# A change to a kernel

A Trainium2 kernel in Tile. Each change is traced through the code before it is run; then its result is given, and at the end why.

## The inputs

From the reference program:

~~~python
D_MODEL = 1024
BATCH = 1
SEQ = 512
DEPTH = 2
GRID_W = 64
CTX_LEN = 256
HEAD_DIM = 64
N_Q_HEADS = 8
N_KV_HEADS = 2
Q_PER_KV = N_Q_HEADS // N_KV_HEADS
ATTN_WIDTH = N_Q_HEADS * HEAD_DIM
KV_WIDTH = N_KV_HEADS * HEAD_DIM
WINDOW = 128
BLOCK = 128
ROPE_BASE = 10000.0
POOL_WINDOWS = (2, 4, 8, 16)
POOL_GROUP = 64
POOL_WIDTH = POOL_GROUP * len(POOL_WINDOWS)
CONV_WIDTH = 256
CONV_K = 31
N_BRANCH = 3
SPLIT_POOL = POOL_WIDTH
SPLIT_Q = SPLIT_POOL + ATTN_WIDTH
SPLIT_K = SPLIT_Q + KV_WIDTH
SPLIT_V = SPLIT_K + KV_WIDTH
SPLIT_CONV = SPLIT_V + 2 * CONV_WIDTH
IN_WIDTH = SPLIT_CONV + N_BRANCH * D_MODEL
D_FF = 4 * D_MODEL
ALPHA = (2 * DEPTH) ** 0.25
BETA = (8 * DEPTH) ** -0.25
LN_EPS = 1e-5
NEG = -1e30
kernel_name = "hybrid_pool_swa_conformer_deepnorm_dit"
_drawn_inputs = setup_inputs
def setup_inputs(seed: int = 0) -> dict:
    key = jax.random.key(seed)
    ks = jax.random.split(key, 32)
    f = jnp.float32
    D = D_MODEL
    def nrm(k, shape, s):
        return jax.random.normal(k, shape, f) * s
    return {
        "x": nrm(ks[0], (BATCH, SEQ, D), 1.0),
        "c": nrm(ks[1], (BATCH, D), 1.0),
        "ctx": nrm(ks[2], (BATCH, CTX_LEN, D), 1.0),
        "c_ctx": nrm(ks[3], (D,), 1.0),
        "w_mod": nrm(ks[4], (DEPTH, D, 6 * D), 0.5 * D ** -0.5),
        "b_mod": nrm(ks[5], (DEPTH, 6 * D), 0.02),
        "w_in": nrm(ks[6], (DEPTH, D, IN_WIDTH), D ** -0.5),
        "b_in": nrm(ks[7], (DEPTH, IN_WIDTH), 0.02),
        "pool_w": nrm(ks[8], (DEPTH, len(POOL_WINDOWS), POOL_GROUP, POOL_GROUP), POOL_GROUP ** -0.5),
        "pool_scale": 1.0 + nrm(ks[9], (DEPTH, POOL_WIDTH), 0.02),
        "w_pool_out": nrm(ks[10], (DEPTH, POOL_WIDTH, D), POOL_WIDTH ** -0.5),
        "attn_sink": nrm(ks[11], (DEPTH, N_Q_HEADS), 0.5),
        "w_attn_out": nrm(ks[12], (DEPTH, ATTN_WIDTH, D), ATTN_WIDTH ** -0.5),
        "conv_w": nrm(ks[13], (DEPTH, CONV_K, CONV_WIDTH), CONV_K ** -0.5),
        "conv_b": nrm(ks[14], (DEPTH, CONV_WIDTH), 0.02),
        "conv_ln_g": 1.0 + nrm(ks[15], (DEPTH, CONV_WIDTH), 0.02),
        "conv_ln_b": nrm(ks[16], (DEPTH, CONV_WIDTH), 0.02),
        "w_conv_out": nrm(ks[17], (DEPTH, CONV_WIDTH, D), CONV_WIDTH ** -0.5),
        "w_out": nrm(ks[18], (DEPTH, D, D), BETA * D ** -0.5),
        "ln1_g": 1.0 + nrm(ks[19], (DEPTH, D), 0.02),
        "ln1_b": nrm(ks[20], (DEPTH, D), 0.02),
        "w_mlp1": nrm(ks[21], (DEPTH, D, D_FF), D ** -0.5),
        "b_mlp1": nrm(ks[22], (DEPTH, D_FF), 0.02),
        "w_mlp2": nrm(ks[23], (DEPTH, D_FF, D), BETA * D_FF ** -0.5),
        "b_mlp2": nrm(ks[24], (DEPTH, D), 0.02),
        "ln2_g": 1.0 + nrm(ks[25], (DEPTH, D), 0.02),
        "ln2_b": nrm(ks[26], (DEPTH, D), 0.02),
    }
def setup_inputs(seed=0):
    import zlib
    import numpy as np
    out = dict(_drawn_inputs(seed))
    spreads = {}
    factors = {'ctx': 8.0,
     'c_ctx': 4.197,
     'b_mod': 3.352,
     'b_in': 8.0,
     'pool_scale': 8.0,
     'attn_sink': 8.0,
     'w_attn_out': 2.76,
     'conv_b': 8.0,
     'conv_ln_g': 8.0,
     'conv_ln_b': 8.0,
     'b_mlp1': 8.0,
     'b_mlp2': 8.0}
    for name, (base, spread) in spreads.items():
        noise = np.random.default_rng([zlib.crc32(name.encode()), seed]).standard_normal(out[name].shape)
        drawn = base * np.exp(spread * noise) if base else spread * noise
        out[name] = __import__('jax').numpy.asarray(drawn.astype(out[name].dtype))
    for name, factor in factors.items():
        out[name] = (out[name] * factor).astype(out[name].dtype)
    return out
~~~

## The kernel

This version passes the check below. Parts that the changes do not touch are left out, as marked.

~~~python
import heapq
from contextlib import ExitStack
import numpy as np
import concourse.bass as bass
import concourse.tile as tile
from concourse import mybir
from concourse._compat import with_exitstack
F32 = mybir.dt.float32
F32R = mybir.dt.float32r
AF = mybir.ActivationFunctionType
ALU = mybir.AluOpType
AX = mybir.AxisListType
PSUM = bass.MemoryType.PSUM
DRAM = bass.MemoryType.DRAM
P = 128
D = 1024
KD = D // P
TL, TC = 512, 256
TA = TL + TC
DEPTH = 2
NH, NKV, HD = 8, 2, 64
SCALE = HD ** -0.5
ALPHA = (2 * DEPTH) ** 0.25
EPS = 1e-5
NEG = -1e30
CK = 31
HALO = CK // 2
PADP = 8
RW = TL + 2 * PADP
RB = 5
NIN = 36
NF = 32
GRP = 4
NGRP = NF // GRP
NRING = 7
W_S = 3500
W_S3 = 12000
W_PT = 5000
W_CN = 10000
W_PV = 1800
NEXTRA = (4, 6)
W_CHAIN = ((51000, 33000, 45000, 45000, 45000, 45000),
           (30000, 42000, 30000, 30000),
           (35000, 35000, 35000, 35000, 80000, 60000))
ON_I0 = "G"
ON_I1 = "GV"
W_MOD = 13000
NST = 3
XTB = 6
WMB = 10
E_A = 100
E_B = 30
W_PP = 2800
W_PC = 0
MODV = (0, 2)
POST = 3
TAIL = 0
TAIL3 = 3
ON_L = "GV"
ON_C = "G"
MODVC = ()
W_VAL = 9000
EV_MOD = 3500
W_CONV0 = 145000
W_QR = 35000
W_PU = 10000
W_CT = 3000
EV_CONV = 2400
T_POOL, T_Q, T_K, T_V, T_A, T_B, T_G = 0, 2, 6, 7, 8, 10, 12
T_PRE = (T_A, T_B, T_A + 1, T_B + 1, T_POOL)
POOL_W = (2, 4, 8, 16)
SHUF = [(i + 16) % 32 for i in range(32)]
@with_exitstack
def backbone(ctx: ExitStack, tc: tile.TileContext, I: dict, out: bass.AP):
    nc = tc.nc
    V, S, G, T = nc.vector, nc.scalar, nc.gpsimd, nc.tensor
    cst = ctx.enter_context(tc.tile_pool(name="cst", bufs=1))
    ab = ctx.enter_context(tc.tile_pool(name="ab", bufs=1))
    dram = ctx.enter_context(tc.tile_pool(name="dram", bufs=1, space=DRAM))
    psa = ctx.enter_context(tc.tile_pool(name="psa", bufs=2, space=PSUM))
    cnt = {"n": 0}
    def uid(s):
        cnt["n"] += 1
        return f"{s}_{cnt['n']}"
    def bank(pool=None):
        return (pool or psa).tile([P, 512], F32, tag="ps", name=uid("ps"))
    def load(pool, ap, tag, **kw):
        t = pool.tile(list(ap.shape), F32, tag=tag, name=uid(tag), **kw)
        nc.sync.dma_start(out=t, in_=ap)
        return t
    ident = load(cst, I["ident"], "ident")
    idr = cst.tile([P, P], F32R, tag="idr", name="idr")
    V.tensor_copy(idr, ident)
    mhalf = cst.tile([P, 8], F32, tag="mhalf", name="mhalf")
    V.memset(mhalf, -0.5)
    unit = cst.tile([P, 2, 32], F32, tag="unit", name="unit")
# ... lines 97 to 99 left out
    sc = cst.tile([P, KD, 32], F32, tag="sc", name="sc")
    AB = [
        [ab.tile([P, KD, TA], F32R, tag=f"{n}{h}", name=f"act{n}{h}") for h in "hl"]
        for n in "ab"
    ]
    wp = ctx.enter_context(tc.tile_pool(name="wp", bufs=NRING))
    ring = {"n": 0, "lo": 0, "extra": None, "size": NRING, "on": "GGV", "early": 0}
    def raw():
        return wp.tile([P, 512], F32, tag="raw", name=uid("raw"), bufs=5)
    def weight_unit(ap):
        with tc.high_priority(ring["early"]):
            return weight_parts(ap)
    def weight_parts(ap):
        r = raw()
        nc.sync.dma_start(out=r, in_=ap)
        pool = wp if ring["n"] % ring["size"] < NRING else ring["extra"]
        ring["n"] += 1
        wh = pool.tile([P, 512], F32R, tag="wh", name=uid("wh"))
        wl = pool.tile([P, 512], F32R, tag="wl", name=uid("wl"))
        S.copy(wh, r)
        ring["lo"] += 1
        e = V if ring["on"][ring["lo"] % len(ring["on"])] == "V" else G
        e.tensor_tensor(out=wl, in0=r, in1=wh[:].bitcast(F32), op=ALU.subtract)
        return wh, wl
    def weight_a(ap):
        u = [weight_unit(ap[:, c:c + 512]) for c in range(0, ap.shape[1], 512)]
        def at(hl, k):
            return u[k // 4][hl][:, (k % 4) * P:(k % 4 + 1) * P]
        return at
    def mm_a_steps(w, x, ks, outs, w0=0, start=True, stop=True):
        for ps, sl in outs:
            for n, k in enumerate(ks):
                first, last = n == 0, n == len(ks) - 1
                for hl, xi in ((0, 0), (0, 1), (1, 0)):
                    T.matmul(ps, w(hl, w0 + n), x[xi][:, k, sl],
                             start=(start and first and hl == 0 and xi == 0),
                             stop=(stop and last and hl == 1))
                yield 3 * (sl.stop - sl.start)
    def mm_b_steps(ps, x, k0, n, tsl, w, cs=slice(0, 512)):
        for k in range(n):
            wh, wl = w[k][0][:, cs], w[k][1][:, cs]
            T.matmul(ps, x[0][:, k0 + k, tsl], wh, start=(k == 0), stop=False)
            T.matmul(ps, x[0][:, k0 + k, tsl], wl, start=False, stop=False)
            T.matmul(ps, x[1][:, k0 + k, tsl], wh, start=False, stop=(k == n - 1))
            yield 3 * (cs.stop - cs.start)
    modT = {}
    grow = {}
    def mod_steps(i, s, c0, n, chunk, psum=None, ps=None, row=None):
        q = n // 4
        ps = bank(psum) if ps is None else ps
        for k in range(KD):
            for j in range(4):
                if j == 0 or (j * q) % w.shape[-1] == 0:
                    w = chunk()
                    c = c0 + j * q
                    nc.sync.dma_start(out=w, in_=I["wmod"][i, s, k, :, c:c + w.shape[-1]])
                o = (j * q) % w.shape[-1]
                T.matmul(ps[32 * j:32 * j + 32, :q], sc[:, k, :], w[:, o:o + q],
                         start=(k == 0), stop=(k == KD - 1))
                if w.shape[-1] == q and j < 3:
                    yield
            yield
        mod_finish(i, s, c0, n, ps, row)
        yield
    def mod_sums_steps(i, s, chunk, psum):
        rows = 2 if i == 0 or s < 2 else 1
        acc = [chunk() for _ in range(rows)]
        for k in range(KD):
            w = chunk()
            nc.sync.dma_start(out=w, in_=I["wmod"][i, s, k])
            for r in range(rows):
                for h in range(2):
                    o, x = (t[:, h * 512:(h + 1) * 512] for t in (acc[r], w))
                    if k == 0:
                        V.tensor_scalar(out=o, in0=x, scalar1=sc[:, k, r:r + 1], scalar2=None, op0=ALU.mult)
                    else:
                        V.scalar_tensor_tensor(out=o, in0=x, scalar=sc[:, k, r:r + 1], in1=o,
                                               op0=ALU.mult, op1=ALU.add)
            yield
        ps = bank(psum)
        for r in range(rows):
            for j in range(4):
                T.matmul(ps[32 * j:32 * j + 32, :256], unit[:, r, :], acc[r][:, j * 256:(j + 1) * 256],
                         start=(r == 0), stop=(r == rows - 1))
        yield
        mod_finish(i, s, 0, D, ps, None)
        yield
    def mod_finish(i, s, c0, n, ps, row):
        q = n // 4
        if row is None:
            row = cst.tile([P, 256], F32, tag="row", name=uid("row"))
            nc.sync.dma_start(out=row, in_=I["bmod"][i, s])
        V.tensor_add(row, ps[:, :q], row)
        if s in (2, 5):
            V.tensor_scalar(out=row, in0=row, scalar1=(0.5 if s == 2 else 1.0) / ALPHA, scalar2=None,
                            op0=ALU.mult)
            d = dram.tile([2, D], F32, tag=f"g{i}{s}", name=uid("gd"))
            for j in range(4):
                nc.sync.dma_start(out=d[:, j * q:(j + 1) * q], in_=row[32 * j:32 * j + 2, :])
            grow[i, s] = d
        else:
# ... lines 201 to 203 left out
            if (i, s) not in modT:
                modT[i, s] = cst.tile([P, 2, KD], F32, tag=f"mT{i % 2}{s}", name=uid("mT"))
# ... lines 206 to 211 left out
    LS, CS = slice(0, TL), slice(TL, TA)
    def split(hi, lo, src, eh, el):
        if eh is S:
            S.copy(hi, src)
        else:
            eh.tensor_copy(hi, src)
        el.tensor_tensor(out=lo, in0=src, in1=hi.bitcast(F32), op=ALU.subtract)
    def stats(pool, n):
        return pool.tile([P, n, 6], F32, tag=f"st{n}", name=uid("st"), bufs=8 if n < 4 else 1)
    def ln_finish(pool, st, eps=EPS):
        mv = pool.tile([P, 2], F32, tag="mv", name=uid("mv"), bufs=6)
        V.bn_aggr(mv, st)
        rs = pool.tile([P, 3], F32, tag="rs", name=uid("rs"), bufs=6)
        V.tensor_scalar(out=rs[:, 0:1], in0=mv[:, 1:2], scalar1=eps, scalar2=None, op0=ALU.add)
        G.tensor_tensor(out=rs[:, 1:2], in0=rs[:, 0:1], in1=mhalf[:, 0:1], op=ALU.pow)
        V.scalar_tensor_tensor(out=rs[:, 2:3], in0=mv[:, 0:1], scalar=-1.0, in1=rs[:, 1:2],
                               op0=ALU.mult, op1=ALU.mult)
        return mv[:, 0:1], rs[:, 1:2], rs[:, 2:3]
    def ln_stats(pool, xt):
        st = stats(pool, 2)
        for h in range(2):
            V.bn_stats(st[:, h, :], xt[:, h * 512:(h + 1) * 512])
        return ln_finish(pool, st)
    def normalise(h, xt, nt, ln):
        mu, rs, nmr = ln
        if h == 0:
            V.tensor_scalar(out=nt, in0=xt, scalar1=mu, scalar2=rs, op0=ALU.subtract, op1=ALU.mult)
        else:
            S.activation(nt, xt, AF.Identity, bias=nmr, scale=rs)
    def modulate(pool, h, nt, i, s, st, dst, tt, onv):
        sh, scl = modT[i, s][:, st, :], modT[i, s + 1][:, st, :]
        ps = bank()
        for k in range(4):
            T.transpose(ps[:, k * P:(k + 1) * P], nt[:, k * P:(k + 1) * P], ident)
        hf = pool.tile([P, 4, P], F32, tag="hf", name=uid("hf"), bufs=2)
# ... lines 247 to 255 left out
        sl = (slice(None), slice(4 * h, 4 * h + 4), slice(tt * P, (tt + 1) * P))
        split(dst[0][sl], dst[1][sl], hf[:, :, :], S, G)
    def glu(pool, scratch, j, ps_a, ps_b, b_in, st):
        n = TL if st == 0 else TC
        sg = scratch("sgb")
        S.activation(sg[:, :n], ps_b, AF.Sigmoid, bias=b_in[:, T_B + j:T_B + j + 1])
        gl = pool.tile([P, n + 2 * HALO], F32, tag=f"gl{st}", name=uid("gl"), bufs=2)
        G.memset(gl[:, 0:HALO], 0.0)
        G.memset(gl[:, HALO + n:], 0.0)
        mid = gl[:, HALO:HALO + n]
        S.activation(mid, ps_a, AF.Identity, bias=b_in[:, T_A + j:T_A + j + 1])
        G.tensor_tensor(out=mid, in0=mid, in1=sg[:, :n], op=ALU.mult)
        return gl
    def conv_steps(pool, banks, cvec, gls, st, accs):
        n = TL if st == 0 else TC
        for j in range(2):
            gl, run = gls[j, st], banks(j)[:, :n]
            acc = pool.tile([P, n], F32, tag=f"ca{st}", name=uid("ca"), bufs=2)
# ... lines 274 to 315 left out
    def pool_branch(scratch, j, ps, b_in, inv, st, dst):
# ... lines 317 to 351 left out
        sl = (slice(None), 4 + j, slice(base, base + n))
        split(dst[0][sl], dst[1][sl], d[:, :], V, G)
    def rope(sh, qf, cs):
        V.stream_shuffle(out=sh, in_=qf[:, LS], mask=SHUF)
        G.tensor_tensor(out=sh, in0=sh, in1=cs[:, 1, :], op=ALU.mult)
        V.tensor_mul(qf[:, LS], qf[:, LS], cs[:, 0, :])
        V.tensor_add(qf[:, LS], qf[:, LS], sh)
    def softmax_pv(pp, pss, g, Pt, vtiles, negm, sums, V_, sink, dst, qsl):
        es = pp.tile([P, 4], F32, tag="es", name=uid("es"), bufs=2)
# ... lines 361 to 371 left out
        def transposes(ns):
            big = pss.tile([P, 1024], F32, tag="S", name=uid("pt"))
            for n in ns:
                pt = big[:, (n % 2) * 512:(n % 2 + 1) * 512]
                for a in range(4):
                    T.transpose(pt[:, a * P:(a + 1) * P], Pt[a][:, n * P:(n + 1) * P], ident)
                pts.append(pt)
# ... lines 379 to 381 left out
        for n0 in range(0, nt, 2):
# ... lines 383 to 385 left out
            for n in ns:
                ph = pp.tile([P, 512], F32R, tag="pth", name=uid("pth"), bufs=2)
                pl = pp.tile([P, 512], F32R, tag="ptl", name=uid("ptl"), bufs=2)
# ... lines 389 to 397 left out
        t1 = pp.tile([P, 512], F32R, tag="pth", name=uid("pth"), bufs=2)[0:64, :].bitcast(F32)
        t1 = t1.rearrange("p (a q) -> p a q", a=4)
        S.copy(t1, po[64:128, :].rearrange("p (a q) -> p a q", a=4))
        ot = pp.tile([P, 2, P], F32, tag="ot", name=uid("ot"), bufs=1)
# ... lines 402 to 404 left out
        sl = (slice(None), slice(4 + 2 * g, 6 + 2 * g), qsl)
        split(dst[0][sl], dst[1][sl], ot[:, :, :], V, G)
    def attn_ctx(pp, pss, g, nb, Q, KH, KL, V_, nsink, sink, dst):
        qsl = slice(TL + nb * P, TL + (nb + 1) * P)
        s = pss.tile([P, 1024], F32, tag="S", name=uid("S"))
# ... lines 410 to 414 left out
        negm = pp.tile([P, 4], F32, tag="ngm", name=uid("ngm"), bufs=3)
        mx = pp.tile([P, 4], F32, tag="mx", name=uid("mx"), bufs=3)
        V.tensor_reduce(out=mx, in_=s.rearrange("p (a k) -> p a k", a=4), axis=AX.X, op=ALU.max)
        V.scalar_tensor_tensor(out=negm, in0=mx, scalar=-SCALE, in1=nsink[:, 4 * g:4 * g + 4],
                               op0=ALU.mult, op1=ALU.min)
        sums = pp.tile([P, 4], F32, tag="sums", name=uid("sums"), bufs=3)
        Pt = []
        for a in range(4):
            p = pp.tile([P, 640], F32, tag="P", name=uid("P"), bufs=8)
# ... lines 424 to 428 left out
    def attn_lat(pp, pss, g, n, Q, KH, KL, V_, nsink, sink, dst, masks):
# ... lines 430 to 434 left out
        negm = pp.tile([P, 4], F32, tag="ngm", name=uid("ngm"), bufs=3)
        mx = pp.tile([P, 4], F32, tag="mx", name=uid("mx"), bufs=3)
        sums = pp.tile([P, 4], F32, tag="sums", name=uid("sums"), bufs=3)
        Pt = []
        for a in range(4):
            s = pss.tile([P, 1024], F32, tag="S", name=uid("S"))
# ... lines 441 to 455 left out
            p = pp.tile([P, 640], F32, tag="P", name=uid("P"), bufs=8)
# ... lines 457 to 464 left out
    def tick(cols):
        pe["t"] += cols
        while pe["due"] and pe["due"][0][0] <= pe["t"]:
            drain(heapq.heappop(pe["due"])[2])
        if pe["pace"] is not None and pe["t"] >= pe["next"]:
            pe["next"] = pe["t"] + pe["every"]
            next(pe["pace"], None)
    def drain(steps):
        for cols in steps:
            tick(cols)
    def later(cols, steps):
        pe["n"] += 1
        heapq.heappush(pe["due"], (pe["t"] + cols, pe["n"], steps))
    def flush():
        while pe["due"]:
            drain(heapq.heappop(pe["due"])[2])
    def ready(left):
        while len(pe["due"]) > left:
            drain(heapq.heappop(pe["due"])[2])
    def pace(steps, every, start=0):
        pe["pace"], pe["every"], pe["next"] = steps, every, pe["t"] + start
    consts = {}
    def fetch(i):
        consts[i] = [load(cst, I[n] if n == "inv" else I[n][i], n)
                     for n in ("b_in", "cvec", "inv", "psc", "sink")]
    def w_phase(i, A, B, has_ctx, pre, todo):
        outs_all = [(0, LS), (1, CS)] if has_ctx else [(0, LS)]
        LC = [sl for _, sl in outs_all]
        W = TA if has_ctx else TL
        with ExitStack() as ph:
            sm = ph.enter_context(tc.tile_pool(name=f"smW{i}", bufs=1, reuse_waits="tile"))
# ... lines 496 to 498 left out
            nsink = sm.tile([P, NH], F32, tag="nsink", name=uid("nsink"))
            V.tensor_scalar(out=nsink, in0=sink, scalar1=-1.0, scalar2=None, op0=ALU.mult)
            bg = sm.tile([P, 3 * KD], F32, tag="bg", name=uid("bg"))
            V.tensor_scalar(out=bg, in0=b_in[:, T_G:], scalar1=0.5, scalar2=None, op0=ALU.mult)
            mg = ph.enter_context(tc.tile_pool(name=f"mg{i}", bufs=4, reuse_waits="tile"))
            sgd = [dram.tile([P, W], F32, tag=f"sg{i}{m}", name=uid("sgd")) for m in range(KD)]
            mfd = [dram.tile([P, W], F32, tag=f"mf{i}{m}", name=uid("mfd")) for m in range(KD)]
            mf2 = mfd if has_ctx else [dram.tile([P, W], F32, tag=f"mf2{m}", name=uid("mfd"))
                                       for m in range(KD)]
            mix = ph.enter_context(ExitStack())
            kv = mix.enter_context(tc.tile_pool(name=f"kv{i}", bufs=1, reuse_waits="tile"))
            t12 = mix.enter_context(ExitStack())
            cp = t12.enter_context(tc.tile_pool(name=f"cp{i}", bufs=1, side="right", reuse_waits="tile"))
            def scratch(name):
                return cp.tile([P, RW], F32, tag="t", name=uid(name), bufs=RB)
# ... lines 514 to 518 left out
            psg = ph.enter_context(tc.tile_pool(name=f"psg{i}", bufs=2, space=PSUM, reuse_waits="tile"))
            pss = mix.enter_context(tc.tile_pool(name=f"pss{i}", bufs=2, space=PSUM, reuse_waits="tile"))
            if todo:
                pace((x for s in todo[:1] for x in mod_steps(i, s, 0, D, lambda: mg.tile(
                    [P, W], F32, tag="sg", name=uid("wm"))[:, :512])), 10000, 20000)
            def proj(t, sls):
                w = weight_a(I["win"][i, t])
                o = [(bank(psg)[:, :sl.stop - sl.start], sl) for sl in sls]
                drain(mm_a_steps(w, A, range(KD), o))
                return [x[0] for x in o]
            pend = []
            def gate_steps(m, b, w2=None, ks=(), done=None):
                t = KD * b + m
                w = weight_a(I["win"][i, T_G + t])
                g = mg.tile([P, W], F32, tag="sg", name=uid("sg"))
# ... lines 534 to 542 left out
                return g
            def piece(w, ks, w0, g, o, done):
                while ks[0] not in mixed:
                    yield None
                yield from branch_steps(w, ks, w0, g, [o], psg)
                if done:
                    done(g)
            def branch_steps(w, ks, w0, g, outs, pool):
                for _, sl in outs:
                    ps = bank(pool)[:, :sl.stop - sl.start]
                    yield from mm_a_steps(w, B, ks, [(ps, sl)], w0)
                    V.scalar_tensor_tensor(out=g[:, sl], in0=g[:, sl], scalar=1.0, in1=ps,
                                           op0=ALU.add, op1=ALU.mult)
            def gated_steps():
# ... lines 557 to 559 left out
                if not has_ctx:
# ... lines 561 to 564 left out
                    def merge(m, e):
                        d = mg.tile([P, W], F32, tag="sg", name=uid("sg"))
                        nc.sync.dma_start(out=d, in_=mfd[m])
                        G.tensor_tensor(out=d, in0=d, in1=e, op=ALU.add)
                        nc.sync.dma_start(out=mf2[m], in_=d)
# ... lines 570 to 576 left out
                def merge(m, e):
                    G.tensor_tensor(out=d[m], in0=d[m], in1=e, op=ALU.add)
                    nc.sync.dma_start(out=mfd[m], in_=d.pop(m))
# ... lines 580 to 587 left out
            def weight_half(m):
                w = weight_unit(I["wbr"][i, m][:, 0:4 * P])
                return lambda hl, k: w[hl][:, k * P:(k + 1) * P]
            mixed = set()
            other = gated_steps()
            def cover(cols):
                while cols > 0:
                    c = next(other, None)
                    if c is None:
                        return
                    tick(c)
                    cols -= c
            cs = load(kv, I["cs"], "cs")
            if has_ctx:
                masks = kv.tile([P, 2, P], F32R, tag="masks", name=uid("masks"))
                V_ = kv.tile([P, 6, NKV, P], F32R, tag="V", name=uid("V"))
            else:
                masks = B[1][:, 6, CS].rearrange("p (m k) -> p m k", m=2)
                V_ = B[1][:, 0:6, CS].rearrange("p t (g d) -> p t g d", g=NKV)
            KH = [kv.tile([P, TA], F32R, tag=f"kh{g}", name=uid("kh")) for g in range(NKV)]
            KL = [kv.tile([P, TA], F32R, tag=f"kl{g}", name=uid("kl")) for g in range(NKV)]
            def channels(t, sls):
                qf = kv.tile([P, TA], F32, tag="qf", name=uid("qf"))
                w = weight_a(I["win"][i, t])
                for sl in sls:
                    ps = bank(psg)[:, :sl.stop - sl.start]
                    drain(mm_a_steps(w, A, range(KD), [(ps, sl)]))
                    S.activation(qf[:, sl], ps, AF.Identity, bias=b_in[:, t:t + 1])
                return qf
            def query(Q, g, jj, temp):
                t = T_Q + 2 * g + jj
                qf = channels(t, LC)
                rope(temp, qf, cs)
                qf = qf[:, :W].rearrange("p (b c) -> p b c", c=TC)
                for par in range(2):
                    r = slice(64 * par, 64 * par + 64)
                    ro = slice(64 - 64 * par, 128 - 64 * par)
                    q = Q[2 * jj + par]
                    S.copy(q[r], qf[r])
                    V.tensor_tensor(out=q[ro], in0=qf[r], in1=q[r].bitcast(F32), op=ALU.subtract)
# ... lines 628 to 637 left out
            def stages(gen, branch):
                yield 0
                wait = next(gen, None)
                if wait is None:
                    mixed.add(branch)
                else:
                    later(wait, stages(gen, branch))
            def convolution():
                accs = []
                yield from conv_steps(cp, lambda j: bank(), cvec, gls, 0, accs)
                later(W_CT, stages(conv_norm(cp, scratch, cvec, accs, 0, B), 2))
# ... lines 649 to 651 left out
            def values():
                pt = pss.tile([P, 1024], F32, tag="S", name=uid("vt"))
                for t in range(6):
                    T.transpose(pt[:, t * P:(t + 1) * P], vf[:, t * P:(t + 1) * P], ident)
                src = pt[:, :6 * P].rearrange("p (t g d) -> p t g d", t=6, g=NKV)
                for g in range(NKV):
                    for t in (slice(0, 4), slice(4, 6)):
                        vh, vl = (V_[:, t, g, c:c + 64] for c in (0, 64))
                        S.copy(vh, src[:, t, g, :])
                        V.tensor_tensor(out=vl, in0=src[:, t, g, :], in1=vh.bitcast(F32), op=ALU.subtract)
                yield 0
# ... lines 663 to 672 left out
            def queries():
                return [kv.tile([P, W], F32R, tag=f"q{a}", name=uid("q"))[:, :].rearrange(
                    "p (b c) -> p b c", c=TC) for a in range(4)]
            Q = queries()
# ... lines 677 to 681 left out
            def pool_products():
                for j in range(2):
                    pw = scratch("pw")[:, :P]
                    nc.sync.dma_start(out=pw, in_=I["poolw"][i, j])
                    pwh = cp.tile([P, P], F32R, tag="pwh", name=uid("pwh"))
                    pwl = cp.tile([P, P], F32R, tag="pwl", name=uid("pwl"))
# ... lines 688 to 700 left out
            if has_ctx:
                accs = {}
                for st, _ in outs_all:
                    big = pss.tile([P, 1024], F32, tag="S", name=uid("cp"))
# ... lines 705 to 721 left out
            pp = mix.enter_context(tc.tile_pool(name=f"pp{i}", bufs=1, side="right", reuse_waits="tile"))
            def rope_temp():
                if not has_ctx:
                    return scratch("rt")[:, :TL]
                return pp.tile([P, TL], F32, tag="rt", name=uid("rt"), bufs=1)
            if todo:
                for _ in pe["pace"]:
                    pass
                pace((x for s in todo[1:] for x in mod_steps(i, s, 0, D, lambda: pp.tile(
                    [P, 256], F32, tag="wm", name=uid("wm"), bufs=3))), EV_MOD)
            def items():
                nq = None
                for g in range(NKV):
                    if g:
                        Q[:] = nq or queries()
                        if not nq:
                            for jj in range(2):
                                query(Q, g, jj, rope_temp())
                    for n in range(4):
                        if not has_ctx and g == 0 and n in (1, 2):
                            nq = nq or [B[0][:, 2 * a:2 * a + 2, CS] for a in range(4)]
                            query(nq, 1, n - 1, rope_temp())
                        yield attn_lat(pp, pss, g, n, Q, KH, KL, V_, nsink, sink, B, masks)
                        if has_ctx and n % 2:
                            yield attn_ctx(pp, pss, g, n // 2, Q, KH, KL, V_, nsink, sink, B)
            queue, flight = items(), {"n": 0, "scores": False, "busy": False, "products": None, "held": []}
            def launch():
                while flight["n"] < 2 and not flight["scores"] and not flight["busy"]:
                    flight["busy"] = True
                    x = next(queue, None)
                    flight["busy"] = False
                    if x is None:
                        return
                    flight["n"] += 1
                    flight["scores"] = True
                    later(0, block_steps(x))
# ... lines 758 to 777 left out
            def resume(x):
                flight["products"] = x
                yield from block_steps(x)
# ... lines 781 to 794 left out
            fin = ph.enter_context(tc.tile_pool(name=f"fin{i}", bufs=3, reuse_waits="tile"))
            drain(other)
            for m in range(KD):
                w = weight_a(I["wbr"][i, m][:, 4 * P:8 * P])
                g = fin.tile([P, W], F32, tag="g", name=uid("fg"))
                nc.sync.dma_start(out=g, in_=sgd[m])
                d = fin.tile([P, W], F32, tag="d", name=uid("fd"))
# ... lines 802 to 809 left out
    xres = {}
    def m_phase(i, A, B, has_ctx, last, todo):
        NT = 6 if has_ctx else 4
        ph = ExitStack()
        psp = ExitStack()
        wx = ph.enter_context(tc.tile_pool(name=f"wx{i}", bufs=NEXTRA[not has_ctx], reuse_waits="tile"))
        sm = ph.enter_context(tc.tile_pool(name=f"smM{i}", bufs=1, reuse_waits="tile"))
        bcp = ph.enter_context(tc.tile_pool(name=f"bc{i}", bufs=4, side="right", reuse_waits="tile"))
        psb = psp.enter_context(tc.tile_pool(name=f"psbM{i}", bufs=5, space=PSUM, reuse_waits="tile"))
        psm = psp.enter_context(tc.tile_pool(name=f"psmM{i}", bufs=1, space=PSUM, reuse_waits="tile"))
        ring.update(extra=wx, size=NRING + NEXTRA[not has_ctx], n=0)
        ws = [weight_unit(I["wout"][i, 0, k]) for k in range(KD)]
        b1 = load(sm, I["b1"][i], "b1")
        def bcast(ap, name):
            t = bcp.tile([P, D], F32, tag="bc", name=uid(name))
            nc.sync.dma_start(out=t, in_=ap.partition_broadcast(P))
            return t
        def rows(tag):
            return [sm.tile([P, D], F32, tag="R", name=uid(tag), bufs=NT) for _ in range(NT)]
        def temp(name):
            return sm.tile([P, 512], F32, tag="t5", name=uid(name), bufs=4)
        def half(src, h):
            t = temp("xh")
            nc.sync.dma_start(out=t, in_=src[:, h * 512:(h + 1) * 512])
            return t
        def post(y, st, lng, lnb, mode=POST):
            mu, rs, nmr = ln_finish(sm, st, EPS / ALPHA ** 2)
            for h in range(2):
                yh, hs = y[:, h * 512:h * 512 + 512], slice(h * 512, h * 512 + 512)
                if (mode >> h) & 1:
                    V.scalar_tensor_tensor(out=yh, in0=yh, scalar=mu, in1=lng[:, hs],
                                           op0=ALU.subtract, op1=ALU.mult)
                    V.scalar_tensor_tensor(out=yh, in0=yh, scalar=rs, in1=lnb[:, hs],
                                           op0=ALU.mult, op1=ALU.add)
                else:
                    S.activation(yh, yh, AF.Identity, bias=nmr, scale=rs)
                    V.tensor_mul(yh, yh, lng[:, hs])
                    G.tensor_tensor(out=yh, in0=yh, in1=lnb[:, hs], op=ALU.add)
        def norm_mod(y, li, s, tt, wait):
            ln = ln_stats(sm, y)
            for h in range(2):
                yh = y[:, h * 512:(h + 1) * 512]
                normalise(1, yh, yh, ln)
            p0 = tc.cur_priority
            def transposes():
                for h in range(2):
                    with tc.high_priority(tc.cur_priority - p0):
                        modulate(sm, h, y[:, h * 512:(h + 1) * 512], li, s, tt // 4, B, tt,
                                 MODVC if s == 0 else MODV)
                    yield 1024
            later(wait, transposes())
        gb = [bcast(grow[i, 2][st], "g1") for st in range(2 if has_ctx else 1)]
        lng, lnb = bcast(I["ln1_g"][i], "lng"), bcast(I["ln1_b"][i], "lnb")
        R = rows("R")
        sts = [stats(sm, 2) for _ in range(NT)]
        x1d = [dram.tile([P, D], F32, tag=f"x1_{i}_{tt}", name=uid("x1d")) for tt in range(NT)]
        passes = [(0, range(2)), (1, range(4)), (0, range(2, 4))]
        if has_ctx:
            passes = [(0, range(2)), (1, range(4)), (0, range(2, NT)), (1, range(4, NT))]
        seen = set()
        for h, tts in passes:
            if seen:
                ring["early"] = E_A
                ws = [weight_unit(I["wout"][i, h, k]) for k in range(KD)]
                ring["early"] = 0
            hs = slice(h * 512, (h + 1) * 512)
            for tt in tts:
                xh = half(xres[tt], h)
                ps = bank(psb)
                drain(mm_b_steps(ps, A, 0, KD, slice(tt * P, (tt + 1) * P), ws))
                V.tensor_mul(ps, ps, gb[tt // 4][:, hs])
                V.tensor_add(R[tt][:, hs], ps, xh)
                V.bn_stats(sts[tt][:, h, :], R[tt][:, hs])
                if tt in seen:
                    post(R[tt], sts[tt], lng, lnb)
                    nc.sync.dma_start(out=x1d[tt], in_=R[tt])
                    norm_mod(R[tt], i, 3, tt, W_CHAIN[0 if has_ctx else 1][tt])
                seen.add(tt)
        acc = None
        streams = [LS] + ([CS] if has_ctx else [])
        def hidden(ps, sl, ft, k):
            n = sl.stop - sl.start
            r = temp("hr")[:, :n]
            S.activation(r, ps, AF.Relu, bias=b1[:, ft:ft + 1])
            S.activation(r, r, AF.Square)
            split(A[0][:, k, sl], A[1][:, k, sl], r, V, V)
        def mlp1(ft, sls, w=None):
            w = w or weight_a(I["w1"][i, ft])
            for sl in sls:
                ps = bank(psb)[:, :sl.stop - sl.start]
                drain(mm_a_steps(w, B, range(KD), [(ps, sl)]))
                hidden(ps, sl, ft, ft % (2 * GRP))
        def mlp2(g, ws, tts, hs=(0, 1), outer=False):
            order = [(h, tt) for tt in tts for h in hs] if outer else [(h, tt) for h in hs for tt in tts]
            for h, tt in order:
                if (g, h) not in ws:
                    ws[g, h] = [weight_unit(I["w2"][i, g, h, k]) for k in range(GRP)]
                parts = [slice(0, 512)]
                if last and done.get((tt, h)) == NGRP - 1 and tt == NT - 1:
                    parts = [slice(0, 256), slice(256, 512)]
                pss = []
                for cs in parts:
                    pss.append(bank(psb)[:, cs])
                    drain(mm_b_steps(pss[-1], A, (g * GRP) % (2 * GRP), GRP, slice(tt * P, (tt + 1) * P),
                                     ws[g, h], cs))
                ps = pss[0]
                hs_ = slice(h * 512, (h + 1) * 512)
                a = acc[tt][:, hs_]
                done[tt, h] = done.get((tt, h), 0) + 1
                if done[tt, h] < NGRP:
                    V.tensor_add(a, ps, a)
                    if done[tt, h] == NGRP - 1:
                        V.tensor_mul(a, a, gb[tt // 4][:, hs_])
                        G.tensor_tensor(out=a, in0=a, in1=half(x1d[tt], h), op=ALU.add)
                    continue
                for cs, ps in zip(parts, pss):
                    V.tensor_mul(ps, ps, gb[tt // 4][:, hs_][:, cs])
                    V.tensor_add(a[:, cs], ps, a[:, cs])
                st = sts[tt]
                m = st.shape[1] // 2
                for n in range(m):
                    V.bn_stats(st[:, h * m + n, :], a[:, n * 512 // m:(n + 1) * 512 // m])
                if done[tt, 1 - h] < NGRP:
                    continue
                post(acc[tt], sts[tt], lng, lnb, POST if not last else TAIL3 if tt == NT - 1 else TAIL)
                if last:
                    for q in range(2):
                        qs = slice(q * 512, q * 512 + 512)
                        nc.sync.dma_start(out=out[tt * P:(tt + 1) * P, qs], in_=acc[tt][:, qs])
                    continue
                if tt < 4:
                    xres[tt] = dram.tile([P, D], F32, tag=f"x2_{i}_{tt}", name=uid("x2d"))
                    nc.sync.dma_start(out=xres[tt], in_=acc[tt])
                norm_mod(acc[tt], i + 1, 0, tt, W_CHAIN[2][tt])
        done = {}
        w = [weight_a(I["w1"][i, f]) for f in range(GRP)]
        acc = rows("acc")
        for t in acc:
            nc.sync.dma_start(out=t, in_=I["b2"][i].partition_broadcast(P))
        w2s = {}
        for n, sl in enumerate([slice(0, 256), slice(256, 512)] + ([CS] if has_ctx else [])):
            ready(2 if n == 0 or (n == 1 and has_ctx) else 0)
            for f in range(len(w)):
                mlp1(f, [sl], w[f])
            if n == 0 and not has_ctx:
                mlp2(0, w2s, range(2), (0,))
            if n == 1 and has_ctx:
                w.append(weight_a(I["w1"][i, GRP]))
                mlp1(GRP, [LS], w[GRP])
        ring["on"] = "GGV"
        if todo:
            pace((x for a in todo for x in mod_sums_steps(*a, lambda: bcp.tile(
                [P, D], F32, tag="bc", name=uid("wm")), psm)), W_MOD)
        for g in range(NGRP):
            if len(w) <= (g + 1) * GRP < NF:
                mlp1((g + 1) * GRP, streams)
            if g == NGRP - 2:
                if todo:
                    for _ in pe["pace"]:
                        pass
                pace(None, 0)
                gb = [bcast(grow[i, 5][st], "g2") for st in range(2 if has_ctx else 1)]
                lng, lnb = bcast(I["ln2_g"][i], "lng"), bcast(I["ln2_b"][i], "lnb")
                sts = [stats(sm, 4 if last and tt == NT - 1 else 2) for tt in range(NT)]
            if g == 0 and not has_ctx:
                mlp2(g, w2s, range(2, 4), (0,))
                mlp2(g, w2s, range(4), (1,))
            elif g < NGRP - 2 or (g == NGRP - 2 and not has_ctx):
                mlp2(g, w2s, range(NT))
            elif g == NGRP - 2:
                mlp2(g, w2s, range(4))
            else:
                ring["on"] = ON_L
                mlp2(g, w2s, range(4), outer=True)
                if has_ctx:
                    ring["on"] = ON_C
                    mlp2(g, w2s, range(4, NT))
                    w2s = {}
                    ring["early"] = E_B
                    mlp2(g - 1, w2s, range(4, NT))
                    ring["early"] = 0
            w2s = {k: v for k, v in w2s.items() if k[0] >= g}
            for f in range(1, GRP):
                if g + 1 < NGRP:
                    mlp1((g + 1) * GRP + f, streams)
        pre = None
        if not last:
            ws = [weight_a(I["win"][i + 1, t]) for t in T_PRE]
            pss = [bank(psb) for _ in T_PRE]
            for c in (0, 256):
                ready(2 if c else 4)
                for w, ps in zip(ws, pss):
                    drain(mm_a_steps(w, B, range(KD), [(ps[:, c:c + 256], slice(c, c + 256))]))
            flush()
            fetch(i + 1)
            pre = {"ps": pss, "close": psp.close}
        ring.update(extra=None, size=NRING, n=0)
        ph.close()
        if last:
            psp.close()
        return pre
    A, B = AB
    for tt in range(6):
        xres[tt] = I["x"][tt * P:(tt + 1) * P, :] if tt < 4 else I["ctx"][(tt - 4) * P:(tt - 3) * P, :]
    ring["on"] = "V"
    with tc.manual_schedule(engines={mybir.EngineType.PE}):
        psp = ExitStack()
        psb = psp.enter_context(tc.tile_pool(name="psb", bufs=5, space=PSUM, reuse_waits="tile"))
        with tc.tile_pool(name="init", bufs=1, reuse_waits="tile") as ip, \
                tc.tile_pool(name="psi", bufs=1, space=PSUM, reuse_waits="tile") as psi:
# ... lines 1020 to 1022 left out
            nT = ip.tile([P, KD, TA], F32, tag="nT", name="nT")
            xts = []
            for tt in range(6):
                xts.append(ip.tile([P, D], F32, tag="xt", name=uid("xt"), bufs=6))
                nc.sync.dma_start(out=xts[tt], in_=xres[tt])
            brow = load(ip, I["bmod0"], "brow")
            def mods(c):
                pm = bank(psi)
                for n, s in enumerate((1, 0)):
                    yield from mod_steps(0, s, c * 512, 512, lambda: ip.tile(
                        [P, 512], F32, tag="wm", name=uid("wm"), bufs=WMB), ps=pm[:, n * 256:n * 256 + 256],
                        row=brow[:, 2 * s + c, :])
            def scale_shift(ks, st, sl, e):
                for k in ks:
                    sh, scl = modT[0, 0][:, st, k:k + 1], modT[0, 1][:, st, k:k + 1]
                    S.activation(A[0][:, k, sl], nT[:, k, sl], AF.Identity, bias=sh, scale=scl)
                    V.tensor_scalar(out=nT[:, k, sl], in0=nT[:, k, sl], scalar1=scl, scalar2=sh,
                                    op0=ALU.mult, op1=ALU.add)
                    e.tensor_tensor(out=A[1][:, k, sl], in0=nT[:, k, sl], in1=A[0][:, k, sl].bitcast(F32),
                                    op=ALU.subtract)
            steps = mods(0)
            for tt in range(6):
                ln = ln_stats(ip, xts[tt])
                for h in range(2):
                    hs = xts[tt][:, h * 512:(h + 1) * 512]
                    normalise(h, hs, hs, ln)
                    ps = bank()
                    for k in range(4):
                        T.transpose(ps[:, k * P:(k + 1) * P], hs[:, k * P:(k + 1) * P], ident)
# ... lines 1052 to 1059 left out
            for _ in steps:
                pass
            pres = [bank(psb) for _ in T_PRE]
            for c in range(2):
                ring["on"] = (ON_I0, ON_I1)[c]
                ws = [weight_a(I["win"][0, t][:, c * 512:c * 512 + 512]) for t in T_PRE]
                scale_shift(range(4 * c, 4 * c + 4), 0, LS, V)
# ... lines 1067 to 1080 left out
        for i in range(DEPTH):
# ... lines 1082 to 1085 left out
            A, B = B, A
# ... lines 1087 to 1101 left out
    def cols(w, n):
        return w.reshape(DEPTH, KD, P, n, P).transpose(0, 3, 2, 1, 4).reshape(DEPTH, n, P, KD * P)
# ... lines 1104 to 1139 left out
        tt = np.arange(8)
# ... lines 1141 to 1147 left out
def kernel(**inputs):
# ... lines 1149 to 1152 left out
    I = {
        k[3:]: nc.dram_tensor(k, v.shape, mybir.dt.from_np(v.dtype), kind="ExternalInput").ap()
        for k, v in arrays.items()
    }
    out = nc.dram_tensor("out_0", (TL, D), F32, kind="ExternalOutput").ap()
# ... lines 1158 to 1162 left out
~~~

## The check

Each version is built for the chip and then run in the instruction-level simulator with its race detector on. The run must end, and the outputs must be finite and agree with the reference within bounds. A version can fail by a data race, a semaphore race, a deadlock, NaN or inf, wrong values, a read of memory that it has not written, or a refusal by the build. The simulator fills memory that was never written with NaN and refuses most reads of bytes that still belong to an earlier tile. Tile gives a tile its slot at its first write; tiles of one tag take their slots in the order in which the code first writes them, while other ready work may be reordered; a deadlock over slots is found when the kernel is built.

## Change 1, to the kernel above

~~~diff
--- before.py
+++ after.py
@@ -38,7 +38,7 @@
 W_PT = 5000
 W_CN = 10000
 W_PV = 1800
-NEXTRA = (4, 6)
+NEXTRA = (4, 8)
 W_CHAIN = ((51000, 33000, 45000, 45000, 45000, 45000),
            (30000, 42000, 30000, 30000),
            (35000, 35000, 35000, 35000, 80000, 60000))
@@ -135,12 +135,12 @@
                              start=(start and first and hl == 0 and xi == 0),
                              stop=(stop and last and hl == 1))
                 yield 3 * (sl.stop - sl.start)
-    def mm_b_steps(ps, x, k0, n, tsl, w, cs=slice(0, 512)):
+    def mm_b_steps(ps, x, k0, n, tsl, w, cs=slice(0, 512), start=True, stop=True):
         for k in range(n):
             wh, wl = w[k][0][:, cs], w[k][1][:, cs]
-            T.matmul(ps, x[0][:, k0 + k, tsl], wh, start=(k == 0), stop=False)
+            T.matmul(ps, x[0][:, k0 + k, tsl], wh, start=(start and k == 0), stop=False)
             T.matmul(ps, x[0][:, k0 + k, tsl], wl, start=False, stop=False)
-            T.matmul(ps, x[1][:, k0 + k, tsl], wh, start=False, stop=(k == n - 1))
+            T.matmul(ps, x[1][:, k0 + k, tsl], wh, start=False, stop=(stop and k == n - 1))
             yield 3 * (cs.stop - cs.start)
     modT = {}
     grow = {}
@@ -925,22 +925,46 @@
                 for cs, ps in zip(parts, pss):
                     V.tensor_mul(ps, ps, gb[tt // 4][:, hs_][:, cs])
                     V.tensor_add(a[:, cs], ps, a[:, cs])
-                st = sts[tt]
-                m = st.shape[1] // 2
-                for n in range(m):
-                    V.bn_stats(st[:, h * m + n, :], a[:, n * 512 // m:(n + 1) * 512 // m])
-                if done[tt, 1 - h] < NGRP:
-                    continue
-                post(acc[tt], sts[tt], lng, lnb, POST if not last else TAIL3 if tt == NT - 1 else TAIL)
-                if last:
-                    for q in range(2):
-                        qs = slice(q * 512, q * 512 + 512)
-                        nc.sync.dma_start(out=out[tt * P:(tt + 1) * P, qs], in_=acc[tt][:, qs])
-                    continue
-                if tt < 4:
-                    xres[tt] = dram.tile([P, D], F32, tag=f"x2_{i}_{tt}", name=uid("x2d"))
-                    nc.sync.dma_start(out=xres[tt], in_=acc[tt])
-                norm_mod(acc[tt], i + 1, 0, tt, W_CHAIN[2][tt])
+                finish(tt, h)
+        def finish(tt, h):
+            hs_ = slice(h * 512, (h + 1) * 512)
+            a, st = acc[tt][:, hs_], sts[tt]
+            m = st.shape[1] // 2
+            for n in range(m):
+                V.bn_stats(st[:, h * m + n, :], a[:, n * 512 // m:(n + 1) * 512 // m])
+            if done[tt, 1 - h] < NGRP:
+                return
+            post(acc[tt], sts[tt], lng, lnb, POST if not last else TAIL3 if tt == NT - 1 else TAIL)
+            if last:
+                for q in range(2):
+                    qs = slice(q * 512, q * 512 + 512)
+                    nc.sync.dma_start(out=out[tt * P:(tt + 1) * P, qs], in_=acc[tt][:, qs])
+                return
+            if tt < 4:
+                xres[tt] = dram.tile([P, D], F32, tag=f"x2_{i}_{tt}", name=uid("x2d"))
+                nc.sync.dma_start(out=xres[tt], in_=acc[tt])
+            norm_mod(acc[tt], i + 1, 0, tt, W_CHAIN[2][tt])
+        def context_end(g, ws):
+            tts = range(4, NT)
+            pss = {(tt, h): bank(psb) for tt in tts for h in range(2)}
+            for gg, first in ((g, True), (g - 1, False)):
+                for h in range(2):
+                    if (gg, h) not in ws:
+                        ring["early"] = E_B
+                        ws[gg, h] = [weight_unit(I["w2"][i, gg, h, k]) for k in range(GRP)]
+                        ring["early"] = 0
+                    for tt in tts:
+                        ps, hs_ = pss[tt, h], slice(h * 512, (h + 1) * 512)
+                        drain(mm_b_steps(ps, A, (gg * GRP) % (2 * GRP), GRP, slice(tt * P, (tt + 1) * P),
+                                         ws[gg, h], start=first, stop=not first))
+                        done[tt, h] += 1
+                        if not first:
+                            x1 = half(x1d[tt], h)
+                            V.tensor_add(ps, ps, acc[tt][:, hs_])
+                            V.tensor_mul(ps, ps, gb[1][:, hs_])
+                            V.tensor_add(acc[tt][:, hs_], ps, x1)
+                            finish(tt, h)
+                    del ws[gg, h]
         done = {}
         w = [weight_a(I["w1"][i, f]) for f in range(GRP)]
         acc = rows("acc")
@@ -949,13 +973,18 @@
         w2s = {}
         for n, sl in enumerate([slice(0, 256), slice(256, 512)] + ([CS] if has_ctx else [])):
             ready(2 if n == 0 or (n == 1 and has_ctx) else 0)
-            for f in range(len(w)):
+            for f in range(GRP):
                 mlp1(f, [sl], w[f])
-            if n == 0 and not has_ctx:
-                mlp2(0, w2s, range(2), (0,))
+            if not has_ctx:
+                if n == 0:
+                    mlp2(0, w2s, range(2), (0,))
+                    w.append(weight_a(I["w1"][i, GRP]))
+                mlp1(GRP, [sl], w[GRP])
             if n == 1 and has_ctx:
                 w.append(weight_a(I["w1"][i, GRP]))
                 mlp1(GRP, [LS], w[GRP])
+            if n == 2:
+                mlp1(GRP, [sl], w[GRP])
         ring["on"] = "GGV"
         if todo:
             pace((x for a in todo for x in mod_sums_steps(*a, lambda: bcp.tile(
@@ -983,11 +1012,7 @@
                 mlp2(g, w2s, range(4), outer=True)
                 if has_ctx:
                     ring["on"] = ON_C
-                    mlp2(g, w2s, range(4, NT))
-                    w2s = {}
-                    ring["early"] = E_B
-                    mlp2(g - 1, w2s, range(4, NT))
-                    ring["early"] = 0
+                    context_end(g, {k: v for k, v in w2s.items() if k[0] == g})
             w2s = {k: v for k, v in w2s.items() if k[0] >= g}
             for f in range(1, GRP):
                 if g + 1 < NGRP:
~~~

### Trace

1. Hunks in order.
   - `NEXTRA` (4, 8): `wx` in the layer without context gets 8 `wh` and 8 `wl` slots instead of 6, and the ring size goes 13 to 15.
   - `mm_b_steps`: new `start`, `stop` arguments gate the accumulation flags.
   - `mlp2` tail becomes `finish(tt, h)`; it touches `sts`, `acc`, `out`, `xres`.
   - `context_end`: four `psb` banks, `w2` units in the ring, `A` at CS columns, `half` (tag `t5`), `gb[1]`, `done`.
   - First mlp1 loop: `range(GRP)`; `w[GRP]` is loaded earlier without context.
   - The last group calls `context_end` on a filtered dict.

2. SBUF space, layer 1 m_phase. `ab`: 4 × 8 × 768 × 4 = 98304. `wp`: 7 × 4096 + 5 × 2048 = 38912. `wx`: 8 × 4096 = 32768. `R` (shared by `acc`): 4 × 4096 = 16384. `t5`: 8192. `hf`: 4096. `bc`: 16384. Sum 215040, plus `cst` and small tiles. The Trainium skill puts usable space near 208 KiB = 212992, with 224 KiB active, so this needs resolving.
   Layer 0 w_phase of the passing code: 98304 + 38912 + `mg` 4 × 3072 = 12288 + `kv` (cs 4096, masks 1024, V 6144, kh/kl 12288, qf 3072, q 12288 = 38912) + `pp` (P 20480, pth/ptl 8192, ot 1024, rt 2048, wm 3072 = 34816) = 223232. `kv`, `mg` and `pp` are open together, and `cst` is below them as well. That already builds, so the limit in force (its setting is not printed) is above 223232 plus `cst`. The new peak is 8192 bytes below that, and the m_phase small tiles (stats, mv, rs, b1) are about 1 KiB. It fits.

3. Ring, layer 1. Could the earlier `w[GRP]` run out of slots? `n` restarts at 0. The wout passes use units 0 to 23. `w[0..3]` are 24 to 31, `w2s[0,0]` is 32 to 35, `w[GRP]` is 36 and 37, and `w2s[0,1]` is 38 to 41.
   Modulo 15, units 24 to 29 are in `wx`, 30 to 36 in `wp`, 37 to 44 in `wx`. Unit 36 is the seventh of `wp` and replaces 21; unit 37 replaces 22 in `wx`; both belong to the last wout pass, which the code finishes first. Unit 38 replaces 23, and 39 replaces 24, half of `w[0]`, whose last matmul is in the n = 1 trip. Unit 39 is first written after that trip. Live at most: 8 + 4 + 2 = 14 of 15. No slot wait points forward.
   In the wout passes, unit 23 replaces 8, last read in the tt = 3 trip of pass two, also earlier in code.

4. mlp1 coverage without context. Trip n = 0: f 0 to 3 on 0:256, `mlp2(0, ..., range(2), (0,))`, append, `mlp1(4, [0:256], w[4])`. Trip n = 1: f 0 to 3, then f 4, on 256:512. `len(w)` is 5, and at g = 0 `len(w) <= 4` is false, so tile 4 is computed once, over both slices. It writes A at k = 4, which the wout passes alone read before. B 0:256 was read by f 0 to 3 just ahead, so its readiness is the same.
   With context: n = 0 and 1 run f 0 to 3, n = 1 appends and does LS, n = 2 does CS for f 0 to 3 and then f 4. This equals the old `range(len(w))`.

5. `finish`. It is defined before any call; `done`, `acc` and `sts` are bound by call time. `finish` runs after both `parts`, as the old lines did; `return` stands for `continue`. With m = 2 for the last tile the slices are unchanged.

6. `context_end` counts. Context tiles take g = 0 to 5 through `mlp2`, so `done` is 6 and the scaling at `done == NGRP - 1` was not reached for them. The first trip (g = 7) makes 7, the second (g = 6) 8. Is the scaling lost? The new lines do `ps + acc`, times `gb[1]`, plus `x1`: (b2 + all eight groups) × gate + x1, the same value as acc × gate + x1 + ps × gate. `gb[1]` exists with context, and `tt // 4` is 1 for 4 and 5.

7. Hidden data. For g = 7, k0 = 28 % 8 = 4; for g = 6, k0 = 0. Tiles 28 to 31 went to k 4..7, and 24 to 27 are still at k 0..3, because nothing later writes them. Both are valid.

8. Weights. Are stale (6, h) units used? At the end of g = 6 `w2s` keeps keys from 6 up, but the call passes only `k[0] == g`, so (6, 0) and (6, 1) are loaded again. (7, 0) and (7, 1) come from `mlp2(g, w2s, range(4), outer=True)`. With 11 ring slots, 8 are live; (6, 0) needs one unit of (7, 0) released, whose last reads are in the h = 0 trip of the first group. After that trip come 24 matmuls of (7, 1). (6, 1) takes three units of (7, 0) and one of (7, 1), all read before the 24 matmuls of (6, 0). `E_B` raises priority by 30, which does not move a dependency: the copies wait on matmuls earlier in PE's manual order, and those need nothing from the copies.

9. PSUM. Four tiles of tag `ps` in `psb` with 5 slots are held open. First writes come as (4,0), (5,0), (4,1), (5,1). Does anything else take `psb` meanwhile? Due chains call `modulate`, whose `bank()` is `psa`; `pace(None, 0)` stopped the mod steps, which used `psm`. So 4 of 5. The five T_PRE banks come after every release, and the releasing VectorE lines need only `acc`, `gb[1]` and `x1`.
   Accumulation: `start=first` clears at k = 0 of g = 7 only; g = 6 has no start and adds where bits are set. The skill says a start clears its whole bank; each group owns its own bank, and transposes go to other banks. `stop` is true only at the end.

10. New operands. `V.tensor_add(ps, ps, acc...)` and the multiply have one PSUM input and fp32 PSUM output, within the skill's one-PSUM-input rule. The third writes SBUF. `x1` is loaded from `x1d[tt]`, written for all six tiles; one `t5` slot of four. `acc` CS rows were summed on VectorE earlier. Tile orders all of these by their accesses.

11. Weighing. No fault survives. The riskiest access is the resumed accumulation for g = 6 in four open banks; it closes on `pss = {(tt, h): bank(psb) ...}` with 4 of 5 slots and `start=first`. Residual risk lies in the scheduler with `E_B` and in the exact space limit. The forecast is a pass.

Verdict before the run: it passes the check (chance of passing: 86 in 100).

### Result

The version passed the check.

## Why change 1 passed

A near version deadlocked:

~~~text
DeadlockException: Deadlock detected!
Tile wh_1912_10638 (needed by I-10640, InstTensorCopy from kernel.py::119) is waiting for a slot of tag 'wh' of pool 'wx0' (bufs=4); all of that tag's slots are held by wh_1855_10308, wh_1858_10314, wh_1861_10320, wh_1872_10398.
Tile raw_1940_10760 (needed by I-10761, InstDMACopy from kernel.py::114) is waiting for a slot of tag 'raw' of pool 'wp' (bufs=5); all of that tag's slots are held by raw_1911_10636, raw_1914_10642, raw_1921_10708, raw_1924_10714, raw_1937_10754.
[cut]
~~~

From that version to this one:

~~~diff
--- before.py
+++ after.py
@@ -1013,5 +1013,5 @@
                 if has_ctx:
                     ring["on"] = ON_C
-                    context_end(g, w2s)
+                    context_end(g, {k: v for k, v in w2s.items() if k[0] == g})
             w2s = {k: v for k, v in w2s.items() if k[0] >= g}
             for f in range(1, GRP):
~~~

The likeliest break was the weight ring in the last context step. After the g = 6 step, `w2s = {k: v for k, v in w2s.items() if k[0] >= g}` still holds (6, 0) and (6, 1). The call's filter `if k[0] == g` hides them, so `if (gg, h) not in ws` loads group 6 again and the old units end at `mlp2(6, ...)`.

The near version passed `w2s` whole, moving the old units' last reads into `context_end`. The context ring has 7 + 4 = 11 slots. Counted from the code, group 6 takes units 138 to 145, and `wx0` gets units with n % 11 from 7 to 10: 139 to 142, all four of its slots. The next unit for `wx0` is 150, the first of w1 tile 31. That `mlp1` precedes `context_end` in the matmuls' order, so neither can proceed.

The message fits: `wx0` (bufs=4), held by `wh_1855`, `wh_1858`, `wh_1861` (likely (6, 0)) and `wh_1872` (likely (6, 1)); `wh_1912` is likely unit 150. The full `raw` tag is a consequence: loads wait behind those copies.

The rule comes from code and message: a slot stays held until its tile's last access, here the last read of the weights. Now group 6 reloads as units 160 to 167, replacing 149 to 156, all read earlier. The build stopped the near version, so nothing reached a chip.

The trace in hindsight. Step 8 decided it: it names the filter, the reload and the slots. Its counts recompute: unit 163 replaces one of (7, 0), and 164 to 167 replace three of (7, 0) and one of (7, 1). It asked only whether stale units are used and did not say that keeping them would block tile 31. Step 4's "which the wout passes alone read before" is not shown: `proj` also runs over `range(KD)` of its `A`, and the line passing the buffers is left out. Step 2's totals recompute to 215040 and 223232 bytes; the shape of `cs` is inferred and the builder's limit is unprinted. The pass settles the space and `E_B` doubts for the build.

To carry over. When a change keeps ring-loaded weights for a later reuse, count the units loaded between their first use and that reuse, pool by pool, and check that no slot needed in between waits on the later read.
